# A change to a kernel

A Trainium2 kernel in raw Bass. Each change is traced through the code before it is run; then its result is given, and at the end why.

## The inputs

From the reference program:

~~~python
D_MODEL = 1024
BATCH = 1
SEQ = 256
DEPTH = 1
N_META = 16
RET_HEADS = 8
RET_QK_DIM = 128
RET_V_DIM = 128
RET_CHUNK = 128
ROPE_BASE = 10000.0
LRU_WIDTH = D_MODEL
LRU_BLOCKS = 4
LRU_BLOCK = LRU_WIDTH // LRU_BLOCKS
CONV_WIDTH = 4
LRU_C = 8.0
FFN_HIDDEN = ((8 * D_MODEL // 3 + 255) // 256) * 256
RET_QK = RET_HEADS * RET_QK_DIM
RET_V = RET_HEADS * RET_V_DIM
IN_COLS = 2 * RET_QK + 2 * RET_V + 2 * LRU_WIDTH + 2 * D_MODEL
NORM_EPS = 1e-6
CHUNK = 64
D_MIX = D_MODEL
D_MLSTM = D_MIX // 2
N_MLSTM_HEADS = 4
DH_MLSTM = D_MLSTM // N_MLSTM_HEADS
CONV_W = 4
D_GMLP = D_MIX - D_MLSTM
N_GMLP_GROUPS = 8
DG_GMLP = D_GMLP // N_GMLP_GROUPS
GMLP_BLOCK = 128
D_IN = 4 * D_MLSTM + 2 * N_MLSTM_HEADS + 2 * D_GMLP
N_EXPERT_GROUPS = 4
EXPERTS_PER_GROUP = 8
N_EXPERTS = N_EXPERT_GROUPS * EXPERTS_PER_GROUP
TOP_K = 2
D_FF_EXPERT = 512
MOE_BLOCK = 128
EPS = 1e-6
_drawn_inputs = setup_inputs
def setup_inputs(seed=0):
    out = dict(first_inputs(seed))
    for name, value in second_inputs(seed + 1).items():
        if name != "x":
            out[name + "_2"] = value
    return out
def setup_inputs(seed=0):
    import zlib
    import numpy as np
    out = dict(_drawn_inputs(seed))
    spreads = {}
    factors = {'lru_ba': 64.0,
     'lru_bx': 44.841,
     'b_igate_2': 64.0,
     'g_mlstm_out_2': 12.014,
     'g_gmlp_v_2': 49.28,
     'b_spatial_2': 64.0,
     'g_gmlp_out_2': 11.611,
     'b_router_group_2': 48.812,
     'b_router_expert_2': 24.703,
     'final_g_2': 8.382,
     'ffn_norm_w': 2.741,
     'norm2_g_2': 7.123}
    for name, (base, spread) in spreads.items():
        noise = np.random.default_rng([zlib.crc32(name.encode()), seed]).standard_normal(out[name].shape)
        drawn = base * np.exp(spread * noise) if base else spread * noise
        out[name] = __import__('jax').numpy.asarray(drawn.astype(out[name].dtype))
    for name, factor in factors.items():
        out[name] = (out[name] * factor).astype(out[name].dtype)
    return out
~~~

## The kernel

This version passes the check below. Parts that the changes do not touch are left out, as marked.

~~~python
from contextlib import ExitStack
import numpy as np
import concourse.bass as bass
from concourse import mybir
F32 = mybir.dt.float32
F32R = mybir.dt.float32r
ALU = mybir.AluOpType
ACT = mybir.ActivationFunctionType
AX = mybir.AxisListType
P = 128
D = 1024
KT = D // P
T = 256
NM = 16
TT = T + NM
# ... lines 16 to 24 left out
PAIRS = (20, 16)
RSZ = 2200
# ... lines 27 to 33 stand in the diff
    ang = (np.arange(TT, dtype=f)[:, None] * inv[None, :]).astype(f)
    cos, sin = np.cos(ang).astype(f), np.sin(ang).astype(f)
    cs = np.concatenate([cos, sin], axis=1)
# ... lines 37 to 69 left out
        self.sem, self.n = sem, 0
# ... lines 71 to 73 left out
SPAN = [(0, NM), (NM, P), (NM + P, P)]
NW = 3
N_YN, N_CH, N_FLAG, N_POS = 11, 34, 41, 53
PROJ = [("lru0", (0, 1, 2), (0, 1, 2), "DAD"), ("lru1", (0, 1, 2), (3, 4, 5), "DAD"),
# ... lines 78 to 98 left out
NAMES = [p[0] for p in PROJ]
# ... lines 100 to 118 left out
def build(nc, io, out):
    with ExitStack() as ctx:
        def sb(name, shape, dt=F32):
            return ctx.enter_context(nc.sbuf_tensor(name, shape, dt))
        def sem(name):
            return ctx.enter_context(nc.semaphore(name))
        ring = sb("ring", [P, NS, 4096])
        R = sb("R", [P, NREG, RSZ])
# ... lines 127 to 129 left out
        par = sb("par", [P, 160])
# ... lines 131 to 133 left out
        wr = sb("wr", [P, KT, 36])
        rb = sb("rb", [P, 36])
        bif = sb("bif", [4, 2])
        sml = R[:, 5, 2048:2176]
        c40 = sb("c40", [1, 40])
        psum = [ctx.enter_context(nc.psum_tensor(f"pb{i}", [P, 512], F32)) for i in range(8)]
# ... lines 140 to 147 left out
        wh8, wl8 = sb("wh8", [P, KT, 8], F32R), sb("wl8", [P, KT, 8], F32R)
# ... lines 149 to 157 left out
        X = reg(0, 2048, 2)
        prow = [R[:, 9, 0:128], R[:, 9, 128:256]]
        w_lru = R[:, 6:8, :].rearrange("p a b -> p (a b)")[:, 0:4096].rearrange("p (a g k n) -> p a g k n", a=2, g=4, k=2)
        XS = reg(2, 2048, 2)
# ... lines 162 to 165 left out
        vm = st[0:NM, 2:4, :].rearrange("p a b -> p (a b)")
# ... lines 167 to 176 left out
        gv, fg, fnw = R[:, 8, 896:1408], R[:, 9, 0:1024], R[:, 3, 0:1024]
        wsp = R[:, 1, 1024:2048].rearrange("p (g s) -> p g s", g=8)
        sq = reg(1)[:, 1024:2048].rearrange("p (a b) -> p a b", a=2)
        QK, qkT, cqT = reg(3, 2048, 2), R[:, 4, 0:8 * 259].rearrange("p (a b) -> p a b", a=8), reg(5, 2048, 8)
        VE = R[:, 6, 0:2 * 4 * 132].rearrange("p (t h d) -> p t h d", t=2, h=4)
        SO, UG = reg(7, 1024, 2), R[:, 7, 1024:2048].rearrange("p (a b) -> p a b", a=2)
        VG = reg(1, 1024, 2)
# ... lines 184 to 189 left out
        xT = ext[:, 12288:14336].rearrange("p (k t) -> p k t", k=8)
# ... lines 191 to 195 left out
        def gates2(i):
            return tmpb[:, i - 1, :]
        def prods(i):
            return st[:, i - 1, :]
        col, cuts = {}, []
        for page, names in enumerate((ROWS1, ROWS2)):
            at = 0
            for name, n in names:
                col[name] = page * P + at
                cuts.append((name, page, at, n))
                at += n
        assert [c for c in cuts if c[1] == 0][-1][2] + cuts[len(ROWS1) - 1][3] == P
# ... lines 208 to 215 stand in the diff
        s_ring = [sem(f"d_ring{i}") for i in range(NS + 4)]
        s_part, s_parT, s_lpad, s_spl, s_spa_ = (sem(n) for n in ("par_turned", "par_columns", "lru_pad", "splus", "splus_act"))
        s_sq, s_nv, s_np, s_xs, s_nt, s_nh, s_nl = (sem(n) for n in (
            "squares", "mean", "rstd", "x_scaled", "x_turned", "x_hi", "x_lo"))
        s_hi, s_lo, s_mm = sem("w_hi"), sem("w_lo"), sem("w_products")
        s_ea, s_ev = sem("out_by_act"), sem("out_by_dve")
# ... lines 222 to 224 left out
        s_hs, s_hd, s_ho, s_hc = (sem(n) for n in ("head_scores", "head_decayed", "head_out", "head_copied"))
        s_zt, s_zm, s_zh, s_zl = (sem(n) for n in ("z_turned", "z_product", "z_hi", "z_lo"))
        s_on, s_op, s_og = sem("o_mean"), sem("o_rstd"), sem("o_gated")
        s_gt, s_gh, s_gl = sem("go_turned"), sem("go_hi"), sem("go_lo")
# ... lines 229 to 234 stand in the diff
        s_wt, s_ws = sem("ws_turned"), sem("ws_masked")
        s_ms, s_md, s_me, s_mo, s_my = (sem(n) for n in ("m_scores", "m_weights", "m_exp", "m_out", "m_scaled"))
        s_vs, s_vn, s_vp, s_sp, s_gy = (sem(n) for n in ("vg_squares", "vg_dve", "vg_rstd", "spatial", "gated"))
        s_y, s_yp, s_yt, s_yh, s_yl = (sem(n) for n in ("y_dve", "y_rstd", "y_turned", "y_hi", "y_lo"))
# ... lines 239 to 249 left out
        for i, (_, _, kn, _, n) in enumerate(chunks):
# ... lines 251 to 256 left out
        USED, ACC, OUT = [], {}, {}
        n_mm, n_out, EA, EV = 0, {"A": 0, "D": 0}, [], []
        for p, (name, tiles, banks, by) in enumerate(PROJ):
# ... lines 260 to 274 left out
        def pieces_of(name):
            return PIECES[NAMES.index(name)]
# ... lines 277 to 306 left out
        def cut_view(t, c):
            _, _, kn, n = pieces[c]
            return t[:, c % NW, 0:kn * n].rearrange("p (k n) -> p k n", k=kn)
# ... lines 310 to 363 left out
        def gpsimd(e):
            def power(v, m=P):
                k = v.shape[-1]
                return e.tensor_tensor(v, v, desc[0:m, 37:37 + k], ALU.pow)
# ... lines 368 to 376 left out
            for dst, src in (
# ... lines 378 to 383 left out
                    (bif[:, 0:1], io["b_igate_2"].rearrange("a h -> h a")),
                    (bif[:, 1:2], io["b_fgate_2"].rearrange("a h -> h a"))):
                e.dma_start(dst, src).then_inc(s_c, 16)
            e.wait_ge(s_gm, 16)
# ... lines 388 to 396 stand in the diff
                             (fnw, io["final_norm_w"].rearrange("(a n) -> a n", a=1).partition_broadcast(P)[:, 0, :]),
                             (fg, io["final_g_2"].rearrange("(a n) -> a n", a=1).partition_broadcast(P)[:, 0, :])):
                e.dma_start(dst, src).then_inc(s_c2, 16)
            e.wait_ge(s_f1, 3)
# ... lines 401 to 406 left out
            power(gss).then_inc(s_yp, 1)
            e.wait_ge(s_y, 9)
            power(yss).then_inc(s_yp, 1)
# ... lines 410 to 418 stand in the diff
                    power(sml[:, 110 + i:111 + i]).then_inc(s_lp, 1)
# ... lines 420 to 425 left out
        def tensor(e):
            def turn(o, i, n):
                return e.transpose(o, i, ident[0:n, 0:n])
            def triple(o, x, kk, a, b, h, l, start, stop):
                e.matmul(o, x[0][:, kk, a:b], l, start=start, stop=False)
                e.matmul(o, x[1][:, kk, a:b], h, start=False, stop=False)
                return e.matmul(o, x[0][:, kk, a:b], h, start=False, stop=stop)
            def banks_free(p):
                if EA[p - 2] and p > 1:
                    e.wait_ge(s_ea, EA[p - 2])
                if EV[p - 2] and p > 1:
                    e.wait_ge(s_ev, EV[p - 2])
            def piece(name, c, x, whole):
                p = NAMES.index(name)
                _, tiles, banks, _ = PROJ[p]
                _, k0, kn, n = pieces[c]
                first, last = c == PIECES[p][0], c == PIECES[p][-1]
                h, l = cut_view(wh, c), cut_view(wl, c)
                e.wait_ge(s_lo, c + 1)
                for i, b in zip(tiles, banks):
                    a, m = SPAN[i]
                    a -= 0 if whole else NM
                    for k in range(kn):
                        t = triple(psum[b][0:m, 0:n], x, k0 + k, a, a + m, h[:, k, :], l[:, k, :], first and k == 0,
                                   last and k == kn - 1)
                    if last or i == tiles[-1]:
                        t.then_inc(s_mm, 1)
            def all_pieces(name, x, whole):
# ... lines 454 to 464 stand in the diff
                        at += m
                    t.then_inc(s_nt, 1)
            def turn4(b, src, j0):
                for j in (j0, j0 + 1):
                    for i in range(2):
                        t = turn(psum[b][:, (j - j0) * 256 + i * P:(j - j0) * 256 + (i + 1) * P],
                                 src[:, i, j * P:(j + 1) * P], P)
                return t
            e.wait_ge(s_x, 64)
            e.wait_ge(s_par, 16 * len(cuts))
# ... lines 475 to 481 stand in the diff
                for i in range(3):
                    e.wait_ge(*OUT[f"lru{c}", i])
                for k in range(4 * c, 4 * c + 4):
                    if k >= 2:
                        e.wait_ge(s_lruT, k - 1)
                    at = 0
                    for i in range(3):
                        m = SPAN[i][1]
                        src = (linm if i == 0 else lin[:, i - 1, :])[:, k * P:(k + 1) * P]
# ... lines 491 to 664 left out
            for q, c in enumerate(pieces_of("wo0")):
                piece("wo0", c, UA, False)
                if q == 0:
# ... lines 668 to 676 stand in the diff
                    e.wait_ge(*OUT[f"up{j}", i])
                    for k in range(nk):
                        t = turn(psum[1 + i][:, k * P:(k + 1) * P], prods(i)[:, k * P:(k + 1) * P], P)
                    t.then_inc(s_ft, 1)
            for j in range(7):
                if j < 6:
                    banks_free(NAMES.index(f"g{j}"))
# ... lines 684 to 721 stand in the diff
                for i in (1, 2):
                    e.wait_ge(*OUT[name, i])
# ... lines 724 to 780 left out
            def y_turn(half):
# ... lines 782 to 784 left out
                else:
                    e.wait_ge(s_y, N_YN)
                    e.wait_ge(s_yl, 2)
                for g in range(2):
# ... lines 789 to 800 stand in the diff
                    ws_turn(1)
                if q == 3:
# ... lines 803 to 809 stand in the diff
                    spatial(0)
# ... lines 811 to 817 stand in the diff
                else:
                    m_values(3)
                    y_turn(1)
# ... lines 821 to 839 stand in the diff
            e.wait_ge(s_c3, 32)
# ... lines 841 to 845 left out
            def experts(NQ):
                SEL, SWT, XG, YP, SW, HP, HT = expert_tiles()
# ... lines 848 to 906 left out
                def down(p, more):
                    e.wait_ge(s_ht, p + 1)
                    for n in range(2):
                        m = 6 * p + 4 + n
                        w = chunk_view(m)
                        e.wait_ge(*chunk_here(m))
                        if n:
                            g = p // 4 + 1
                            if more:
                                e.wait_ge(s_xgd, 4 * g + p % 4 + 1)
                            elif p:
                                e.wait_ge(s_ypd, p)
                        for k in range(4):
                            for j in range(2):
                                t = e.matmul(psum[3 - n][64 * j:64 * j + 64, :], HT[:, p % 2, k, 64 * j:64 * j + 64],
# ... lines 922 to 927 stand in the diff
                    if p:
# ... lines 929 to 956 left out
        def expert_tiles():
            SEL = R[:, 3, 0:2048].rearrange("p (z i n) -> p z i n", z=2, i=2)
# ... lines 959 to 965 left out
        def scalar(e):
            Copy = ACT.Copy
            def total(src, dst, m=P, w=D):
                return e.activation(square[0:m, 0:w], src, ACT.Square, accum_out=dst)
            state = [0]
            def hi():
                c = state[0]
                if c == len(pieces):
                    return
                state[0] += 1
                i, k, kn, n = pieces[c]
                if c == PIECES[i][0]:
                    e.wait_ge(*ring_turn(i))
                if c >= NW:
                    e.wait_ge(s_mm, USED[c - NW])
                e.activation(cut_view(wh, c), ring_view(i)[:, k:k + kn, :], Copy).then_inc(s_hi, 1)
# ... lines 982 to 991 stand in the diff
                e.dma_start(prow[page][at:at + n, :], par_rows(name)).then_inc(s_par, 16)
            e.wait_ge(s_x, 64)
            for i in range(3):
                m = SPAN[i][1]
                if i:
# ... lines 997 to 1003 stand in the diff
            e.activation(tmp8, tmp8, ACT.Ln).then_inc(s_spa_, 1)
# ... lines 1005 to 1021 left out
            def rot_copy(n):
                m, i = (NM, 0) if n in (6, 9) else (P, (1, 2, 1, 2, 1, 2, 0, 1, 2, 0)[n])
                c = (0, 0, 1, 1, 0, 0, 0, 1, 1, 1)[n]
                dst, a0 = (qT, SPAN[i][0] - NM) if n < 4 else (kT, SPAN[i][0])
# ... lines 1026 to 1030 left out
            def head_out(h):
# ... lines 1032 to 1035 left out
                for i in range(2):
                    if h:
                        e.wait_ge(s_hc, 3 * h)
                    e.activation(st[:, i, 256:384], psum[b][:, i * P:(i + 1) * P], ACT.Square,
# ... lines 1040 to 1050 stand in the diff
                hi()
            lin_out(0)
# ... lines 1053 to 1167 left out
            for q in range(4):
                hi()
                if q == 0:
                    for g in range(2, 4):
# ... lines 1172 to 1187 stand in the diff
                if j < 6:
                    for q, _ in enumerate(pieces_of(f"g{j}")):
# ... lines 1190 to 1200 stand in the diff
                    for _ in pieces_of(f"dn{j - 1}"):
                        hi()
# ... lines 1203 to 1228 stand in the diff
            e.wait_ge(s_rd, 2)
            e.activation(rows(2), rows(2), ACT.Exp, scale=-1.0).then_inc(s_ra, 1)
# ... lines 1231 to 1233 left out
            hi()
# ... lines 1235 to 1244 stand in the diff
            for i in range(2):
                e.wait_ge(*OUT["vg", i + 1])
                e.wait_ge(*((s_vs, 1) if i else (s_f1a, 4)))
# ... lines 1248 to 1254 left out
            hi()
# ... lines 1256 to 1262 stand in the diff
            hi()
            def y_hi(g, j0, b):
# ... lines 1265 to 1275 stand in the diff
                    y_hi(2, 0, 6)
# ... lines 1277 to 1287 stand in the diff
            e.wait_ge(s_rt_d, 29)
            e.activation(c1[:, 14:16], c1[:, 14:16], ACT.Exp).then_inc(s_rt_a, 1)
            def experts(NQ):
                SEL, SWT, XG, YP, SW, HP, HT = expert_tiles()
# ... lines 1292 to 1340 left out
        def vector(e):
            mult, add, sub = ALU.mult, ALU.add, ALU.subtract
            state = [0]
            def lo():
                c = state[0]
                if c == len(pieces):
                    return
                state[0] += 1
                i, k, kn, n = pieces[c]
                e.wait_ge(s_hi, c + 1)
                e.tensor_tensor(cut_view(wl, c), ring_view(i)[:, k:k + kn, :], cut_view(wh, c), sub).then_inc(s_lo, 1)
            def two(g, dst, src, b, sem_in, sem_out):
                e.wait_ge(sem_in, g + 1)
# ... lines 1354 to 1377 stand in the diff
            e.wait_ge(s_spa_, 1)
# ... lines 1379 to 1613 left out
            for q in range(4):
                lo()
                if q == 0:
                    for g in range(2, 4):
                        two(g, al[:, 2 * g:2 * g + 2, 0:T], ah[:, 2 * g:2 * g + 2, 0:T], (2, 5, 6, 7)[g], s_mh, s_ml)
# ... lines 1619 to 1634 stand in the diff
                if j < 6:
                    for q, _ in enumerate(pieces_of(f"g{j}")):
# ... lines 1637 to 1645 stand in the diff
                    for _ in pieces_of(f"up{j}"):
                        lo()
                    for i in (1, 2):
                        e.wait_ge(s_mm, ACC[f"up{j}", i])
# ... lines 1650 to 1688 stand in the diff
                e.wait_ge(s_qc, k // 2 + 1)
# ... lines 1690 to 1815 left out
            def y_lo(g, j0, b):
# ... lines 1817 to 1823 stand in the diff
            y_lo(1, 6, 5)
            e.wait_ge(*OUT["so", 2])
# ... lines 1826 to 1836 left out
            residual("o20", 0)
# ... lines 1838 to 1845 stand in the diff
            def step(op):
                op.then_inc(s_rt_d, route.up())
                e.wait_ge(s_rt_d, route.n)
            def both(c):
                return c1[:, c:c + 2]
            def wide(c, n):
# ... lines 1852 to 1859 stand in the diff
            d32 = desc[:, 0:32].rearrange("p (a n) -> p a n", a=1).broadcast_to([P, 2, 32])
            step(e.tensor_reduce(both(0), Lg, AX.X, ALU.max))
            step(e.tensor_tensor(G, Lg, wide(0, 4), sub))
# ... lines 1863 to 1925 left out
            def experts(NQ):
                SEL, SWT, XG, YP, SW, HP, HT = expert_tiles()
# ... lines 1928 to 1952 left out
                    e.tensor_scalar(XG[g % 2][:, k, :], psum[b][:, :], pc("norm2_g_2", k), None, mult).then_inc(s_xgd, 1)
# ... lines 1954 to 2026 left out
def kernel(**inputs):
# ... lines 2028 to 2030 left out
    arrays, io = {}, {}
# ... lines 2032 to 2035 left out
    for key, a in arrays.items():
        io[key[3:]] = nc.dram_tensor(key, a.shape, mybir.dt.from_np(a.dtype), kind="ExternalInput").ap()
# ... lines 2038 to 2041 left out
~~~

## The check

Each version is built for the chip and then run in the instruction-level simulator with its race detector on. The run must end, and the outputs must be finite and agree with the reference within bounds. A version can fail by a data race, a semaphore race, a deadlock, NaN or inf, wrong values, a read of memory that it has not written, or a refusal by the build. The simulator fills memory that was never written with NaN and refuses most reads of bytes that still belong to an earlier tile.

## Change 1, to the kernel above

~~~diff
--- before.py
+++ after.py
@@ -27,7 +27,7 @@
 NREG = 10
 ROWS1 = [("mix_norm_w", 8), ("conv_w", 32), ("conv_b", 8), ("lru_ba", 8), ("lru_bx", 8), ("lru_lambda", 8),
          ("ffn_norm_w", 8), ("norm1_g_2", 8), ("conv_qk_2", 32), ("norm2_g_2", 8)]
-ROWS2 = [("b_spatial_2", 8), ("g_mlstm_out_2", 4), ("g_gmlp_out_2", 4)]
+ROWS2 = [("b_spatial_2", 8), ("g_mlstm_out_2", 4), ("g_gmlp_out_2", 4), ("final_norm_w", 8)]
 def tables():
     f = np.float32
     inv = (f(10000.0) ** (-np.arange(0, 128, 2, dtype=f) / f(128))).astype(f)
@@ -208,8 +208,10 @@
         n_page2 = at
         def pc(name, i=0):
             return par[:, col[name] + i:col[name] + i + 1]
+        col["both_norms"] = P + n_page2
         def par_rows(name):
-            src = io[name].rearrange("a b -> (a b)") if len(io[name].shape) == 2 else io[name].rearrange("a b c -> (a b c)")
+            axes = ("a", "a b", "a b c")[len(io[name].shape) - 1]
+            src = io[name].rearrange(f"{axes} -> ({axes})")
             return src.rearrange("(r p) -> r p", p=P)
         s_desc, s_x, s_par, s_lru, s_c, s_dec = (sem(n) for n in ("d_desc", "d_x", "d_par", "d_lru", "d_c", "d_dec"))
         s_spa, s_c2, s_c3, s_out = (sem(n) for n in ("d_spa", "d_c2", "d_c3", "d_out"))
@@ -229,6 +231,7 @@
         s_m, s_mt, s_mh, s_ml = sem("mixed"), sem("mixed_turned"), sem("mixed_hi"), sem("mixed_lo")
         s_ft, s_fh, s_fl, s_h2 = (sem(n) for n in ("hidden_turned", "hidden_hi", "hidden_lo", "residual"))
         s_f1, s_f1a, s_f1p = sem("final_dve"), sem("final_squares"), sem("final_rstd")
+        s_dn, s_xn = sem("down_half"), sem("x_normed")
         s_w8h, s_w8l, s_gif, s_gia = sem("if_hi"), sem("if_lo"), sem("if_products"), sem("if_copied")
         s_qt, s_qc, s_cq, s_cs = sem("qk_turned"), sem("qk_copied"), sem("qk_conv"), sem("qk_silu")
         s_ra, s_rd, s_rc, s_rr = sem("rows_act"), sem("rows_dve"), sem("rows_turned"), sem("rows_columns")
@@ -388,9 +391,8 @@
             e.dma_start(reg(7)[:, 0:H1 * TT], io["dec"]).then_inc(s_dec, 16)
             e.wait_ge(s_on, 1)
             power(sml[:, 48:64]).then_inc(s_op, 1)
-            for i in (1, 2):
-                e.wait_ge(s_nv, 3 + i)
-                power(sml[:, i:i + 1]).then_inc(s_np, 1)
+            e.wait_ge(s_nv, 4)
+            power(sml[:, 1:3]).then_inc(s_np, 1)
             e.dma_start(wsp, io["w_spatial_2"][0].rearrange("g t s -> t g s")).then_inc(s_spa, 16)
             for dst, src in ((neg, io["neg"]), (tri, io["tri"]), (R[0:4, 8, 384:896], io["sel"][0:4, :]),
                              (gv, io["g_gmlp_v_2"].partition_broadcast(P)[:, 0, :]),
@@ -410,9 +412,8 @@
             e.wait_ge(s_y, N_YN)
             e.dma_start(tab, io["place"]).then_inc(s_c3, 16)
             e.dma_start(c40[:, :], io["blocks"]).then_inc(s_c3, 16)
-            for i in (1, 2):
-                e.wait_ge(s_nv, 5 + i)
-                power(sml[:, i:i + 1]).then_inc(s_np, 1)
+            e.wait_ge(s_nv, 5)
+            power(sml[:, 1:3]).then_inc(s_np, 1)
             def experts():
                 for i in range(2):
                     e.wait_ge(s_ln, 3 + 4 * i)
@@ -454,11 +455,11 @@
                 banks_free(NAMES.index(name))
                 for c in pieces_of(name):
                     piece(name, c, x, whole)
-            def norm_turn(r, tiles, scaled):
-                e.wait_ge(s_xs, scaled)
+            def norm_turn():
+                e.wait_ge(s_xs, 3)
                 for k in range(KT):
                     at = 0
-                    for i in tiles:
+                    for i in range(3):
                         m = SPAN[i][1]
                         src = (xsm if i == 0 else XS[:, i - 1, :])[:, k * P:(k + 1) * P]
                         t = turn(psum[k][:, at:at + m], src, m)
@@ -475,7 +476,7 @@
             turn(psum[6][:, 0:128], prow[0][0:P, :], P)
             turn(psum[6][:, 128:128 + n_page2], prow[1][0:n_page2, :], n_page2).then_inc(s_part, 1)
             e.wait_ge(s_parT, 1)
-            norm_turn(0, (0, 1, 2), 3)
+            norm_turn()
             e.wait_ge(s_nl, 8)
             UA, UB = (ah, al), (bh, bl)
             def lin_turn(c):
@@ -668,9 +669,16 @@
                     m_turn(1)
                 if q == 1:
                     e.wait_ge(s_ml, 4)
-            all_pieces("wo1", UA, False)
-            norm_turn(1, (1, 2), 5)
-            e.wait_ge(s_nl, 16)
+            def x_turn(name, j0, banks):
+                for i in (1, 2):
+                    e.wait_ge(*OUT[name, i])
+                turn4(banks[0], X, j0).then_inc(s_nt, 2)
+                turn4(banks[1], X, j0 + 2).then_inc(s_nt, 2)
+            banks_free(NAMES.index("wo1"))
+            for q, c in enumerate(pieces_of("wo1")):
+                piece("wo1", c, UA, False)
+                if q == 2:
+                    x_turn("wo0", 0, (2, 5))
             def hidden_turn(j):
                 nk = (512 if j < 5 else 256) // P
                 for i in (1, 2):
@@ -684,38 +692,60 @@
                     if j:
                         e.wait_ge(*OUT[f"g{j - 1}", 2])
                     for q, c in enumerate(pieces_of(f"g{j}")):
-                        piece(f"g{j}", c, UA, False)
+                        if j == 0:
+                            e.wait_ge(s_nl, (12, 12, 14, 16)[q])
+                        piece(f"g{j}", c, UB, False)
+                        if j == 0 and q == 0:
+                            x_turn("wo1", 4, (6, 7))
                         if j and q == 1:
                             hidden_turn(j - 1)
                 else:
                     hidden_turn(5)
+                def down(q, c, i, n, start, stop):
+                    h, l = cut_view(wh, c), cut_view(wl, c)
+                    return triple(psum[4 + 2 * i + n][:, :], UA, 4 * ((j - 1) % 2) + q, i * P, (i + 1) * P,
+                                  h[:, 0, n * 512:(n + 1) * 512], l[:, 0, n * 512:(n + 1) * 512], start, stop)
                 if j:
                     e.wait_ge(s_fl, 2 * j)
                     cs = pieces_of(f"dn{j - 1}")
+                if 0 < j < 6:
                     for q, c in enumerate(cs):
                         e.wait_ge(s_lo, c + 1)
-                        h, l = cut_view(wh, c), cut_view(wl, c)
                         for i in range(2):
                             for n in range(2):
-                                t = triple(psum[4 + 2 * i + n][:, :], UB, 4 * ((j - 1) % 2) + q, i * P, (i + 1) * P,
-                                           h[:, 0, n * 512:(n + 1) * 512], l[:, 0, n * 512:(n + 1) * 512],
-                                           j == 1 and q == 0, j == 6 and c == cs[-1])
+                                t = down(q, c, i, n, j == 1 and q == 0, False)
                         t.then_inc(s_mm, 1)
+                if j == 6:
+                    e.wait_ge(s_lo, cs[-1] + 1)
+                    for n in range(2):
+                        for q, c in enumerate(cs):
+                            for i in range(2):
+                                t = down(q, c, i, n, False, c == cs[-1])
+                            if n:
+                                t.then_inc(s_mm, 1)
+                        if n == 0:
+                            t.then_inc(s_dn, 1)
                 if j < 6:
                     if j:
                         e.wait_ge(s_fl, 2 * j)
                         e.wait_ge(*OUT[f"up{j - 1}", 2])
                     for c in pieces_of(f"up{j}"):
-                        piece(f"up{j}", c, UA, False)
+                        piece(f"up{j}", c, UB, False)
+            e.wait_ge(s_h2, 2)
+            turn4(2, X, 0).then_inc(s_nt, 2)
+            turn4(6, X, 2).then_inc(s_nt, 2)
             e.wait_ge(s_h2, 4)
-            norm_turn(2, (1, 2), 7)
-            e.wait_ge(s_nl, 24)
-            all_pieces("qk0", UA, False)
-            all_pieces("qk1", UA, False)
+            turn4(5, X, 4).then_inc(s_nt, 2)
+            turn4(7, X, 6).then_inc(s_nt, 2)
+            banks_free(NAMES.index("qk0"))
+            for q, c in enumerate(pieces_of("qk0")):
+                e.wait_ge(s_nl, 18 + 2 * q)
+                piece("qk0", c, UB, False)
+            all_pieces("qk1", UB, False)
             e.wait_ge(s_w8l, 1)
             for i in range(2):
                 for k in range(KT):
-                    t = triple(psum[2][:, 8 * i:8 * i + 8], UA, k, i * P, (i + 1) * P, wh8[:, k, :], wl8[:, k, :], k == 0,
+                    t = triple(psum[2][:, 8 * i:8 * i + 8], UB, k, i * P, (i + 1) * P, wh8[:, k, :], wl8[:, k, :], k == 0,
                                k == KT - 1)
             t.then_inc(s_gif, 1)
             for name in ("qk0", "qk1"):
@@ -789,12 +819,12 @@
                     turn4((2, 5)[g] if half else (6, 7)[g], Y, 4 * half + 2 * g).then_inc(s_yt, 1)
             banks_free(NAMES.index("ug"))
             for q, c in enumerate(pieces_of("ug")):
-                piece("ug", c, UA, False)
+                piece("ug", c, UB, False)
                 if q == 0:
                     gate_rows()
             banks_free(NAMES.index("vg"))
             for q, c in enumerate(pieces_of("vg")):
-                piece("vg", c, UA, False)
+                piece("vg", c, UB, False)
                 if q == 1:
                     ws_turn(0)
                 if q == 2:
@@ -803,7 +833,7 @@
                     rows_turned()
             banks_free(NAMES.index("vm"))
             for q, c in enumerate(pieces_of("vm")):
-                piece("vm", c, UA, False)
+                piece("vm", c, UB, False)
                 if q == 2:
                     m_scores(0)
                 if q == 3:
@@ -811,7 +841,7 @@
                     spatial(1)
             banks_free(NAMES.index("so"))
             for q, c in enumerate(pieces_of("so")):
-                piece("so", c, UA, False)
+                piece("so", c, UB, False)
                 if q < 3:
                     m_values(q)
                     m_scores(q + 1)
@@ -821,19 +851,24 @@
             e.wait_ge(s_yl, 2)
             banks_free(NAMES.index("o20"))
             for q, c in enumerate(pieces_of("o20")):
-                piece("o20", c, UB, False)
+                piece("o20", c, UA, False)
                 if q == 1:
                     y_turn(0)
                     e.wait_ge(s_yl, 4)
-            all_pieces("o21", UB, False)
-            e.wait_ge(s_yl, 4)
-            norm_turn(3, (1, 2), 9)
-            e.wait_ge(s_nh, 32)
+            banks_free(NAMES.index("o21"))
+            for q, c in enumerate(pieces_of("o21")):
+                piece("o21", c, UA, False)
+                if q == 2:
+                    e.wait_ge(s_yl, 4)
+                    x_turn("o20", 0, (2, 5))
+            x_turn("o21", 4, (6, 7))
+            e.wait_ge(s_nh, 28)
             e.wait_ge(s_c, 128)
-            for i in range(2):
-                for k in range(KT):
-                    t = e.matmul(psum[0][:, 64 * i:64 * i + 36], xT[:, k, i * P:(i + 1) * P], wr[:, k, :], start=k == 0,
-                                 stop=k == KT - 1)
+            for k in range(KT):
+                if k >= 4:
+                    e.wait_ge(s_nl, 21 + k)
+                for i in range(2):
+                    t = e.matmul(psum[i][:, 0:36], xT[:, k, i * P:(i + 1) * P], wr[:, k, :], start=k == 0, stop=k == KT - 1)
             t.then_inc(s_lg, 1)
             CH = st[:, 0, :].rearrange("p (a i n) -> p a i n", a=8, i=2)[:, 6]
             e.wait_ge(s_rt_d, N_CH)
@@ -922,6 +957,7 @@
                                              w[:, j, k, :], start=k == 0, stop=k == 3)
                         t.then_inc(s_ch, 1)
                 e.wait_ge(s_rt_d, N_POS)
+                e.wait_ge(s_xn, 2)
                 for p in range(NQ):
                     g = p // 4 + 1
                     more = g < NQ // 4
@@ -982,10 +1018,14 @@
             def two(g, dst, b, sem_in, sem_out):
                 e.wait_ge(sem_in, g % 4 + 1)
                 e.activation(dst, psum[b][:, :].rearrange("p (a b) -> p a b", a=2), Copy).then_inc(sem_out, 1)
-            def norm_hi(r, w, n, scale):
+            def norm_hi():
                 for k in range(KT):
-                    e.wait_ge(s_nt, 8 * r + k + 1)
-                    e.activation(ah[:, k, 0:n] if w is None else w[:, k, :], psum[k][:, 0:n], Copy,
+                    e.wait_ge(s_nt, k + 1)
+                    e.activation(ah[:, k, :], psum[k][:, 0:TT], Copy, scale=pc("mix_norm_w", k)).then_inc(s_nh, 1)
+            def x_hi(r, j0, b, dst, scale):
+                e.wait_ge(s_nt, 8 * r + j0 + 2)
+                for k in (j0, j0 + 1):
+                    e.activation(dst[:, k, :], psum[b][:, (k - j0) * T:(k - j0 + 1) * T], Copy,
                                  scale=pc(scale, k)).then_inc(s_nh, 1)
             e.dma_start(desc, io["desc"]).then_inc(s_desc, 16)
             for name, page, at, n in cuts[0::2]:
@@ -997,7 +1037,7 @@
                     e.wait_ge(s_sq, i)
                 total(xm if i == 0 else X[:, i - 1, :], sml[0:m, i:i + 1], m).then_inc(s_sq, 1)
             e.wait_ge(s_parT, 1)
-            norm_hi(0, None, TT, "mix_norm_w")
+            norm_hi()
             e.wait_ge(s_spl, 1)
             e.activation(tmp8, tmp8, ACT.Exp, scale=-1.0).then_inc(s_spa_, 1)
             e.wait_ge(s_spl, 3)
@@ -1040,11 +1080,12 @@
                                  accum_out=ssq[:, i, h:h + 1]).then_inc(s_hc, 1)
                 e.activation(O[:, :, h * P:(h + 1) * P], psum[b][:, 0:2 * P].rearrange("p (a b) -> p a b", a=2),
                              Copy).then_inc(s_hc, 1)
-            def gate_out(name, dst, c, func):
+            def gate_out(name, dst, c, func, scaled=False):
                 b = PROJ[NAMES.index(name)][2]
                 for i in (1, 2):
                     e.wait_ge(s_mm, ACC[name, i])
-                    e.activation(dst[:, i - 1, c * 512:(c + 1) * 512], psum[b[i - 1]][:, :], func).then_inc(s_ea, 1)
+                    e.activation(dst[:, i - 1, c * 512:(c + 1) * 512], psum[b[i - 1]][:, :], func,
+                                 scale=sml[:, i:i + 1] if scaled else 1.0).then_inc(s_ea, 1)
             for _ in range(NW):
                 hi()
             for q in range(4):
@@ -1172,16 +1213,18 @@
                         two(g, ah[:, 2 * g:2 * g + 2, 0:T], (2, 5, 6, 7)[g], s_mt, s_mh)
             for q in range(4):
                 hi()
+                if q == 2:
+                    x_hi(1, 0, 2, bh, "ffn_norm_w")
+                    x_hi(1, 2, 5, bh, "ffn_norm_w")
             for i in (1, 2):
                 e.wait_ge(*OUT["wo1", i])
                 e.wait_ge(s_sq, 2 + i)
                 total(X[:, i - 1, :], sml[:, i:i + 1]).then_inc(s_sq, 1)
-            norm_hi(1, None, T, "ffn_norm_w")
             def hidden_hi(j):
                 nk = (512 if j < 5 else 256) // P
                 for i in (1, 2):
                     e.wait_ge(s_ft, 2 * j + i)
-                    e.activation(bh[:, 4 * (j % 2):4 * (j % 2) + nk, (i - 1) * P:i * P],
+                    e.activation(ah[:, 4 * (j % 2):4 * (j % 2) + nk, (i - 1) * P:i * P],
                                  psum[1 + i][:, 0:nk * P].rearrange("p (a c) -> p a c", a=nk), Copy).then_inc(s_fh, 1)
             for j in range(7):
                 n = 512 if j < 5 else 256
@@ -1190,11 +1233,16 @@
                         if j and q == 1:
                             hidden_hi(j - 1)
                         hi()
+                        if j == 0 and q == 0:
+                            x_hi(1, 4, 6, bh, "ffn_norm_w")
+                            x_hi(1, 6, 7, bh, "ffn_norm_w")
+                    if j == 0:
+                        e.wait_ge(s_np, 4)
                     for i in (1, 2):
                         e.wait_ge(s_mm, ACC[f"g{j}", i])
                         if j:
                             e.wait_ge(*OUT[f"up{j - 1}", i])
-                        e.activation(gates2(i)[:, 0:n], psum[i - 1][:, 0:n], ACT.Silu).then_inc(s_ea, 1)
+                        e.activation(gates2(i)[:, 0:n], psum[i - 1][:, 0:n], ACT.Silu, scale=sml[:, i:i + 1]).then_inc(s_ea, 1)
                 else:
                     hidden_hi(5)
                 if j:
@@ -1203,26 +1251,33 @@
                 if j < 6:
                     for _ in pieces_of(f"up{j}"):
                         hi()
+            e.wait_ge(s_parT, 2)
+            for j0, b in ((0, 2), (2, 6), (4, 5), (6, 7)):
+                x_hi(2, j0, b, bh, "both_norms")
             for i in range(2):
-                e.wait_ge(s_h2, 2 * i + 2)
+                e.wait_ge(s_h2, 3 + i)
                 e.wait_ge(s_sq, 5)
                 if i:
                     e.wait_ge(s_f1a, 1)
                 total(X[:, i, :], sml[:, 108 + i:109 + i]).then_inc(s_f1a, 1)
-            for i in range(2):
-                e.wait_ge(s_f1, i + 1)
-                e.wait_ge(s_f1a, 2 + i)
-                total(XS[:, i, :], sml[:, 1 + i:2 + i]).then_inc(s_f1a, 1)
-            norm_hi(2, None, T, "norm1_g_2")
             e.wait_ge(s_c, 128)
             e.activation(wh8[:, :, :], wif, Copy).then_inc(s_w8h, 1)
             for c in range(2):
-                for _ in range(4):
+                for q in range(4):
                     hi()
+                    if c == 0 and q == 1:
+                        for i in range(2):
+                            e.wait_ge(s_f1, i + 1)
+                            e.wait_ge(s_f1a, 2 + i)
+                            total(XS[:, i, :], sml[:, 1 + i:2 + i]).then_inc(s_f1a, 1)
+                if c == 0:
+                    e.wait_ge(s_f1, 9)
                 e.wait_ge(s_mm, ACC[f"qk{c}", 1])
-                e.activation(QK[:, 0, c * 512:(c + 1) * 512], psum[3 * c][:, :], Copy).then_inc(s_ea, 1)
+                e.activation(QK[:, 0, c * 512:(c + 1) * 512], psum[3 * c][:, :], Copy, scale=sml[:, 1:2]).then_inc(s_ea, 1)
             e.wait_ge(s_gif, 1)
-            e.activation(sml[:, 112:128], psum[2][:, 0:16], Copy).then_inc(s_gia, 1)
+            for i in range(2):
+                t = e.activation(sml[:, 112 + 8 * i:120 + 8 * i], psum[2][:, 8 * i:8 * i + 8], Copy, scale=sml[:, 1 + i:2 + i])
+            t.then_inc(s_gia, 1)
             for g in range(4):
                 two(g, qkT[:, 2 * g:2 * g + 2, 3:259], (5, 6, 7, 5)[g], s_qt, s_qc)
             hi()
@@ -1235,10 +1290,10 @@
             hi()
             e.wait_ge(s_rd, 9)
             e.activation(rows(0), rows(0), ACT.Exp, scale=-1.0).then_inc(s_ra, 1)
-            gate_out("ug", UG, 0, ACT.Gelu_apprx_tanh)
-            for q in range(4):
-                hi()
-            gate_out("vg", VG, 0, ACT.Gelu_apprx_tanh)
+            gate_out("ug", UG, 0, ACT.Gelu_apprx_tanh, True)
+            for q in range(4):
+                hi()
+            gate_out("vg", VG, 0, ACT.Gelu_apprx_tanh, True)
             hi()
             e.wait_ge(s_cq, 32)
             e.activation(flat(cqT), flat(cqT), ACT.Silu).then_inc(s_cs, 1)
@@ -1256,7 +1311,7 @@
             for i in (1, 2):
                 e.wait_ge(s_mm, ACC["vm", i])
                 e.activation(VE[:, i - 1, :, 0:128], psum[i - 1][:, :].rearrange("p (h d) -> p h d", h=4),
-                             Copy).then_inc(s_ea, 1)
+                             Copy, scale=sml[:, i:i + 1]).then_inc(s_ea, 1)
             for q in range(3):
                 hi()
                 m_exp(q + 1)
@@ -1265,11 +1320,11 @@
                 e.wait_ge(s_yt, g + 1)
                 for j in (j0, j0 + 1):
                     s_ = pc("g_mlstm_out_2", j) if j < 4 else pc("g_gmlp_out_2", j - 4)
-                    t = e.activation(bh[:, j, :], psum[b][:, (j - j0) * 256:(j - j0 + 1) * 256], Copy, scale=s_)
+                    t = e.activation(ah[:, j, 0:T], psum[b][:, (j - j0) * 256:(j - j0 + 1) * 256], Copy, scale=s_)
                 t.then_inc(s_yh, 1)
             y_hi(0, 4, 2)
             y_hi(1, 6, 5)
-            gate_out("so", SO, 0, ACT.Sigmoid)
+            gate_out("so", SO, 0, ACT.Sigmoid, True)
             for q in range(4):
                 hi()
                 if q == 1:
@@ -1277,11 +1332,15 @@
                     y_hi(3, 2, 7)
             for q in range(4):
                 hi()
+            x_hi(3, 0, 2, xT, "norm2_g_2")
+            x_hi(3, 2, 5, xT, "norm2_g_2")
             for i in (1, 2):
                 e.wait_ge(*OUT["o21", i])
                 e.wait_ge(*((s_sq, 6) if i == 2 else (s_vs, 2)))
                 total(X[:, i - 1, :], sml[:, i:i + 1]).then_inc(s_sq, 1)
-            norm_hi(3, xT, T, "norm2_g_2")
+            e.wait_ge(s_np, 5)
+            for i in range(2):
+                e.activation(XS[:, i, :], X[:, i, :], Copy, scale=sml[:, 1 + i:2 + i]).then_inc(s_xn, 1)
             M = st[:, 0, :].rearrange("p (a i n) -> p a i n", a=8, i=2)
             e.wait_ge(s_rt_d, 3)
             e.activation(M[:, 1, :, 0:4], M[:, 0, :, 0:4], ACT.Exp).then_inc(s_rt_a, 1)
@@ -1354,24 +1413,32 @@
                 e.tensor_tensor(dst, psum[b][:, :].rearrange("p (a b) -> p a b", a=2), src, sub).then_inc(sem_out, 1)
             def mean(v, n):
                 return e.tensor_scalar(v, v, 1.0 / n, EPS, mult, add)
-            def norm_lo(r, n, scale):
+            def norm_lo():
                 for k in range(KT):
-                    e.wait_ge(s_nh, 8 * r + k + 1)
-                    e.scalar_tensor_tensor(al[:, k, 0:n], psum[k][:, 0:n], pc(scale, k), ah[:, k, 0:n], mult,
+                    e.wait_ge(s_nh, k + 1)
+                    e.scalar_tensor_tensor(al[:, k, :], psum[k][:, 0:TT], pc("mix_norm_w", k), ah[:, k, :], mult,
                                            sub).then_inc(s_nl, 1)
-            def norm_scale(n, i):
+            def x_lo(r, j0, b, scale):
+                e.wait_ge(s_nh, 8 * r + j0 + 2)
+                for k in (j0, j0 + 1):
+                    e.scalar_tensor_tensor(bl[:, k, :], psum[b][:, (k - j0) * T:(k - j0 + 1) * T], pc(scale, k), bh[:, k, :],
+                                           mult, sub).then_inc(s_nl, 1)
+            def norm_scale(i):
                 m = SPAN[i][1]
                 v = sml[0:m, i:i + 1]
-                e.wait_ge(s_sq, n)
+                e.wait_ge(s_sq, i + 1)
                 mean(v, D).then_inc(s_nv, 1)
-                e.wait_ge(s_np, n)
+                e.wait_ge(s_np, i + 1)
                 return e.tensor_scalar(xsm if i == 0 else XS[:, i - 1, :], xm if i == 0 else X[:, i - 1, :], v, None, mult)
             e.wait_ge(s_part, 1)
             e.tensor_copy(par[:, 0:128 + n_page2], psum[6][:, 0:128 + n_page2]).then_inc(s_parT, 1)
+            e.wait_ge(s_parT, 1)
+            e.tensor_tensor(par[:, P + n_page2:P + n_page2 + 8], par[:, col["final_norm_w"]:col["final_norm_w"] + 8],
+                            par[:, col["norm1_g_2"]:col["norm1_g_2"] + 8], mult).then_inc(s_parT, 1)
             for i in range(3):
-                norm_scale(i + 1, i).then_inc(s_xs, 1)
+                norm_scale(i).then_inc(s_xs, 1)
             e.wait_ge(s_parT, 1)
-            norm_lo(0, TT, "mix_norm_w")
+            norm_lo()
             e.memset(lruT[:, :, 0:3], 0.0).then_inc(s_lpad, 1)
             lam = par[:, col["lru_lambda"]:col["lru_lambda"] + 8]
             e.scalar_tensor_tensor(tmp8, lam, -1.0, lam, mult, ALU.max).then_inc(s_spl, 1)
@@ -1619,16 +1686,16 @@
             residual("wo0", 0)
             for q in range(4):
                 lo()
+                if q == 2:
+                    x_lo(1, 0, 2, "ffn_norm_w")
+                    x_lo(1, 2, 5, "ffn_norm_w")
             residual("wo1", 1)
-            for i in (1, 2):
-                norm_scale(3 + i, i).then_inc(s_xs, 1)
-            norm_lo(1, T, "ffn_norm_w")
             def hidden_lo(j):
                 nk = (512 if j < 5 else 256) // P
                 for i in (1, 2):
                     at = (slice(None), slice(4 * (j % 2), 4 * (j % 2) + nk), slice((i - 1) * P, i * P))
                     e.wait_ge(s_fh, 2 * j + i)
-                    e.tensor_tensor(bl[at], psum[1 + i][:, 0:nk * P].rearrange("p (a c) -> p a c", a=nk), bh[at],
+                    e.tensor_tensor(al[at], psum[1 + i][:, 0:nk * P].rearrange("p (a c) -> p a c", a=nk), ah[at],
                                     sub).then_inc(s_fl, 1)
             for j in range(7):
                 n = 512 if j < 5 else 256
@@ -1637,9 +1704,14 @@
                         if j and q == 1:
                             hidden_lo(j - 1)
                         lo()
+                        if j == 0 and q == 0:
+                            x_lo(1, 4, 6, "ffn_norm_w")
+                            x_lo(1, 6, 7, "ffn_norm_w")
+                            e.wait_ge(s_sq, 5)
+                            mean(sml[:, 1:3], D).then_inc(s_nv, 1)
                 else:
                     hidden_lo(5)
-                if j:
+                if 0 < j < 6:
                     for _ in pieces_of(f"dn{j - 1}"):
                         lo()
                 if j < 6:
@@ -1650,39 +1722,52 @@
                         e.wait_ge(*OUT[f"g{j}", i])
                         if j:
                             e.wait_ge(s_ft, 2 * (j - 1) + i)
-                        e.tensor_tensor(prods(i)[:, 0:n], gates2(i)[:, 0:n], psum[1 + i][:, 0:n], mult).then_inc(s_ev, 1)
-            e.wait_ge(s_mm, ACC["dn5"])
-            for i in range(2):
-                for c in range(2):
+                        e.scalar_tensor_tensor(prods(i)[:, 0:n], psum[1 + i][:, 0:n], sml[:, i:i + 1], gates2(i)[:, 0:n], mult,
+                                               mult).then_inc(s_ev, 1)
+            for c in range(2):
+                e.wait_ge(*((s_mm, ACC["dn5"]) if c else (s_dn, 1)))
+                for i in range(2):
                     v = X[:, i, c * 512:(c + 1) * 512]
                     e.tensor_tensor(v, v, psum[4 + 2 * i + c][:, :], add).then_inc(s_h2, 1)
-            s1, ss = sml[:, 108:110], sml[:, 1:3]
-            e.wait_ge(s_c2, 96)
-            for i in range(2):
-                e.wait_ge(s_h2, 2 * i + 2)
-                e.tensor_tensor(XS[:, i, :], X[:, i, :], fnw, mult).then_inc(s_f1, 1)
-            e.wait_ge(s_f1a, 2)
-            mean(s1, D).then_inc(s_f1, 1)
-            e.wait_ge(s_f1p, 1)
-            e.wait_ge(s_f1a, 4)
-            e.tensor_tensor(ss, ss, s1, mult).then_inc(s_f1, 1)
-            e.wait_ge(s_f1, 4)
-            e.tensor_tensor(ss, ss, s1, mult).then_inc(s_f1, 1)
-            e.wait_ge(s_f1, 5)
-            mean(ss, D).then_inc(s_f1, 1)
-            for i in range(2):
-                e.tensor_scalar(X[:, i, :], XS[:, i, :], s1[:, i:i + 1], None, mult).then_inc(s_f1, 1)
-            e.wait_ge(s_f1p, 2)
-            for i in range(2):
-                e.tensor_scalar(XS[:, i, :], XS[:, i, :], s1[:, i:i + 1], ss[:, i:i + 1], mult, mult).then_inc(s_xs, 1)
-            norm_lo(2, T, "norm1_g_2")
+            x_lo(2, 0, 2, "both_norms")
+            x_lo(2, 2, 6, "both_norms")
+            lo()
+            x_lo(2, 4, 5, "both_norms")
+            lo()
+            x_lo(2, 6, 7, "both_norms")
             e.wait_ge(s_w8h, 1)
             e.tensor_tensor(wl8[:, :, :], wif, wh8[:, :, :], sub).then_inc(s_w8l, 1)
+            s1, ss = sml[:, 108:110], sml[:, 1:3]
+            def scales(q):
+                if q == 0:
+                    e.wait_ge(s_c2, 96)
+                    for i in range(2):
+                        e.wait_ge(s_h2, 3 + i)
+                        e.tensor_tensor(XS[:, i, :], X[:, i, :], fnw, mult).then_inc(s_f1, 1)
+                    e.wait_ge(s_f1a, 2)
+                    mean(s1, D).then_inc(s_f1, 1)
+                if q == 2:
+                    e.wait_ge(s_f1p, 1)
+                    e.wait_ge(s_f1a, 4)
+                    e.tensor_tensor(ss, ss, s1, mult).then_inc(s_f1, 1)
+                    e.wait_ge(s_f1, 4)
+                    e.tensor_tensor(ss, ss, s1, mult).then_inc(s_f1, 1)
+                    e.wait_ge(s_f1, 5)
+                    mean(ss, D).then_inc(s_f1, 1)
+                    for i in range(2):
+                        e.tensor_scalar(X[:, i, :], XS[:, i, :], s1[:, i:i + 1], None, mult).then_inc(s_f1, 1)
+                if q == 3:
+                    e.wait_ge(s_f1p, 2)
+                    e.tensor_tensor(ss, ss, s1, mult).then_inc(s_f1, 1)
             for c in range(2):
-                for _ in range(4):
+                for q in range(4):
                     lo()
+                    if c == 0:
+                        scales(q)
+                if c == 0:
+                    e.wait_ge(s_f1, 9)
                 e.wait_ge(s_mm, ACC[f"qk{c}", 2])
-                e.tensor_copy(QK[:, 1, c * 512:(c + 1) * 512], psum[1 + 3 * c][:, :]).then_inc(s_ev, 1)
+                e.tensor_scalar(QK[:, 1, c * 512:(c + 1) * 512], psum[1 + 3 * c][:, :], ss[:, 1:2], None, mult).then_inc(s_ev, 1)
             e.memset(qkT[:, :, 0:3], 0.0).then_inc(s_one, 1)
             e.memset(VE[:, :, :, 128:129], 1.0).then_inc(s_one, 1)
             def conv_qk(k):
@@ -1817,7 +1902,7 @@
                 e.wait_ge(s_yh, g + 1)
                 for j in (j0, j0 + 1):
                     s_ = pc("g_mlstm_out_2", j) if j < 4 else pc("g_gmlp_out_2", j - 4)
-                    t = e.scalar_tensor_tensor(bl[:, j, :], psum[b][:, (j - j0) * 256:(j - j0 + 1) * 256], s_, bh[:, j, :],
+                    t = e.scalar_tensor_tensor(al[:, j, 0:T], psum[b][:, (j - j0) * 256:(j - j0 + 1) * 256], s_, ah[:, j, 0:T],
                                                mult, sub)
                 t.then_inc(s_yl, 1)
             y_lo(0, 4, 2)
@@ -1838,8 +1923,13 @@
             for q in range(4):
                 lo()
             residual("o21", 1)
-            for i in (1, 2):
-                norm_scale(5 + i, i).then_inc(s_xs, 1)
+            for j0, b in ((4, 6), (6, 7)):
+                e.wait_ge(s_nt, 24 + j0 + 2)
+                for k in (j0, j0 + 1):
+                    e.tensor_scalar(xT[:, k, :], psum[b][:, (k - j0) * T:(k - j0 + 1) * T], pc("norm2_g_2", k), None,
+                                    mult).then_inc(s_nl, 1)
+            e.wait_ge(s_sq, 7)
+            mean(sml[:, 1:3], D).then_inc(s_nv, 1)
             L = st[:, 1, 0:72].rearrange("p (i n) -> p i n", i=2)
             M = st[:, 0, :].rearrange("p (a i n) -> p a i n", a=8, i=2)
             route = Tally(s_rt_d)
@@ -1852,8 +1942,9 @@
                 return c1[:, c:c + 2].unsqueeze(2).broadcast_to([P, 2, n])
             e.wait_ge(s_c, 128)
             e.wait_ge(s_lg, 1)
-            step(e.tensor_tensor(L[:, :, :], psum[0][:, 0:128].rearrange("p (i n) -> p i n", i=2)[:, :, 0:36],
-                                 rb[:, :].rearrange("p (a n) -> p a n", a=1).broadcast_to([P, 2, 36]), add))
+            e.wait_ge(s_np, 5)
+            e.scalar_tensor_tensor(L[:, 0, :], psum[0][:, 0:36], sml[:, 1:2], rb[:, :], mult, add)
+            step(e.scalar_tensor_tensor(L[:, 1, :], psum[1][:, 0:36], sml[:, 2:3], rb[:, :], mult, add))
             Lg, Le = L[:, :, 0:4], L[:, :, 4:36]
             G, E4 = M[:, 0, :, 0:4], M[:, 1, :, 0:4]
             dg4 = desc[:, 32:36].rearrange("p (a n) -> p a n", a=1).broadcast_to([P, 2, 4])
~~~

### Trace

1. Hunks in order.
 - `ROWS2` gains `final_norm_w` (8 rows). `col["both_norms"]` is added and `par_rows` takes 1-D inputs. New semaphores are `s_dn` and `s_xn`.
 - gpsimd: two pairs of `power` calls become two calls on `sml[:,1:3]`, waiting for `s_nv` 4 and 5.
 - tensor: `norm_turn` runs only once, and `x_turn`/`turn4` turn raw X into banks 2, 5, 6, 7. The FFN reads UB, hidden goes to UA, dn5 is split by column half, the mLSTM projections read UB, o20/o21 read UA, and the logits use banks 0 and 1.
 - scalar: `x_hi`, scales in the evacuations, XS written with `s_xn`.
 - vector: `x_lo`, `both_norms`, `scales(q)`, scaled products, logits by `scalar_tensor_tensor`.

2. Parameters. ROWS2 sums to 8+4+4+8 = 24, so `n_page2` is 24. `both_norms` is at 152..159, and `par` has 160 columns, so it fits exactly. The 1-D pattern is "a -> (a)". The wait is `16 * len(cuts)`, so it grows with the list. Vector writes 152:160 after `s_parT` 1 and raises it to 2. Scalar waits for 2 before `x_hi(2,...)`; vector's `x_lo(2,...)` waits for `s_nh`, which follows that wait. Whether `tmp8` lies in `par` is in left-out lines.

3. `s_nt`. Norm: 8. wo0: 10, 12. wo1: 14, 16. After dn5: 18, 20, 22, 24. o20: 26, 28. o21: 30, 32. `x_hi(r,j0)` waits for 8r+j0+2: 10, 12, 14, 16, then 18..24, then 26, 28; vector waits for 30 and 32. All match, banks included: (0,2),(2,6),(4,5),(6,7) against `turn4(2,X,0)`, `(6,X,2)`, `(5,X,4)`, `(7,X,6)`. The increment is 2 on a transpose. The Trainium skill's overview says compute semaphores go by 1; no printed wait needs an odd value between, so only acceptance of the amount stays open.

4. `s_nh`: 8, 16, 24, 28; tensor waits for 28. `s_nl`: 8, 16, 24, then four xT writes to 28; tensor waits for 21+k, so 25 for k=4 and 28 for k=7. g0 waits for 12, 12, 14, 16 with two k rows a piece; qk0 waits for 18+2q. Both cover the rows read.

5. Does the wo1/g0 stretch deadlock? With NW=3, wo1's hi calls make wo1[3], g0[0], g0[1], g0[2]. At q=2 hi waits for wo1[2] used, then `x_hi` waits for `s_nt` 10. Tensor issues those turns right after wo1[2], needing only `residual("wo0", 0)`, which vector does before this loop. wo1[3] needs lo from q=0. In g0, hi makes g0[3] after g0[0]; tensor then turns banks 6 and 7, waiting for OUT of wo1. Vector reaches that residual after its four lo calls. No cycle.

6. Banks and buffers there. Tensor has waited for `s_ml` 4, so 2, 5, 6, 7 are free of the mixed turns. The first turns read X columns 0:512 while the wo1 residual writes 512:1024. bh is written while wo1 reads UA. Hidden then enters UA after `s_ft`, behind wo1, and the skill's tensor page says matmuls complete in program order. `down` takes banks 6 and 7 after `s_nl` 16.

7. rstd. Vector waits for `s_sq` 5, mean raises `s_nv` to 4, `power` raises `s_np` to 4. Scalar waits for 4 before Silu; vector's product waits for OUT of g0, behind that. r is a row factor, so silu(r·g)·(r·u) is the old value.

8. dn5. Entering j=6, pieces d0, d1, a0 (qk0's first) are converted. Tensor waits for lo of d1, does n=0 on banks 4 and 6, raises `s_dn`, then n=1 on 5 and 7 with two `s_mm` increments, the same count as before. Vector adds 4 and 6 meanwhile: disjoint banks. `s_h2` 2 frees bank 6, and 4 frees 5 and 7. Bank 2 held hidden(5), closed by `s_fl` 12.
 Scalar's two hi calls (a1, a2) need d0 and d1 used. Vector dropped two lo calls at j=6 and has two between the `x_lo` calls, so the count holds.

9. `scales`. `s_f1` goes 1, 2 (XS), 3, 4, 5, 6, 7, 8 (X), 9. Scalar's XS totals at q=1 wait for `s_f1` 1 and 2, raised in vector's q=0 step, which needs `s_f1a` 2, raised earlier by scalar. Vector q=2 needs hi at scalar q=2, after the totals, and `s_f1a` 4. No cycle. X is overwritten at 7 and 8: tensor's turns are closed through `s_nh` 24, scalar's total through `s_f1a` 2. The final ss is rstd·s1, the factor the old XS carried, and `both_norms` carries the weights. Both engines wait for `s_f1` 9 before QK.

10. gif. Bank 2 is written after `s_w8l`, which vector raises after its last `x_lo`, so bank 2 is drained. Two copies share one increment on the last; the skill's PSUM page gives ScalarE a strict FIFO. Later gates, vm and so use `sml[:,1:3]`. The next printed write is scalar's o21 total, behind `gate_out("so")`. Whether `gss` or `yss` shares these columns is in left-out lines.

11. y_hi/y_lo fill ah/al `0:T`; so reads UB, o20/o21 read UA. Banks 2 and 5 are free at `s_yl` 2, and 6 and 7 at `s_yl` 4. `x_turn("o20")` waits for a residual that vector does before the o21 lo calls; scalar's `x_hi(3)` comes after the last hi. No cycle. xT is now written while o21 reads UA; xT is a slice of `ext`, whose relation to ah/al is left out. If xT overlay the bh/bl side the swap would make it safe; that cannot be checked.

12. Logits. With k outside, two open groups in one bank would clear each other's written-bits; here i picks bank 0 or 1, each with its own start, so sums hold. Vector waits for `s_lg` and `s_np` 5, and one `step` remains, so `N_CH` and `N_POS` hold. `s_nv` 5 needs `s_sq` 7, counted 6 and 7. One PSUM tensor input each with pointer scalars is legal.

13. XS for the experts: scalar writes after `s_np` 5, tensor waits for `s_xn` 2 before the piece loop. XS's earlier readers finished before `s_f1` 9. Left-out waiters on `s_xs` or old `s_np` values cannot be seen.

14. Weighing. Every printed count, bank and cycle closes. The riskiest new access is the bank 6 turn at `s_h2` 2, closed by the c-outer residual and the n-outer dn5. What remains lies in unseen aliases (`ext`, `tmp8`, `ah`) and the increment by 2. The forecast is a pass.

Verdict before the run: it passes the check (chance of passing: 75 in 100).

### Result

The version passed the check. It also gave the right result on a Trainium2 chip.

## Why change 1 passed

A near version failed with a data race:

~~~text
PsumBankConflict: PSUM bank conflict (core 0): DVE READ(pb2) and the earlier Activation READ(pb2) both use PSUM bank 2, partitions 0-31, and nothing orders them: the earlier instruction is Activation instruction #225 and engine DVE is only synchronized with Activation instructions through #224.
Prior Instruction I-2679 : ACT Activation out=[dt.float32r@bh_set+256:[[2048, 128], [1, 256]]] in=[dt.float32@pb2_set+256:[[512, 128], [1, 256]], 0, dt.float32@par_set+73:[[160, 128], [1, 1]], 0] func=ActivationFunctionType.Copy  update:S[x_hi]++1
[cut]
~~~

From that version to this one:

~~~diff
--- before.py
+++ after.py
@@ -1420,6 +1420,6 @@
                                            sub).then_inc(s_nl, 1)
             def x_lo(r, j0, b, scale):
+                e.wait_ge(s_nh, 8 * r + j0 + 2)
                 for k in (j0, j0 + 1):
-                    e.wait_ge(s_nh, 8 * r + k + 1)
                     e.scalar_tensor_tensor(bl[:, k, :], psum[b][:, (k - j0) * T:(k - j0 + 1) * T], pc(scale, k), bh[:, k, :],
                                            mult, sub).then_inc(s_nl, 1)
~~~

The place that could most easily have broken is the bank shared by two k rows. `turn4` puts two k rows of X in one PSUM bank, and `x_hi` and `x_lo` both read it. ScalarE makes two reads and raises `s_nh` after each; VectorE then reads the same bank. The line that keeps them apart is `e.wait_ge(s_nh, 8 * r + j0 + 2)` ahead of the k loop: VectorE starts only when both ScalarE reads are done.

The near version waited for `8 * r + k + 1` inside the loop. For r=1, k=0 that is 9, which only the first ScalarE read has to meet. The second raises `s_nh` to 10. It reads `pb2_set+256` with scale `par_set+73`: `ffn_norm_w` starts at column 72, so this is k=1. VectorE was ordered only through instruction 224, while 225 still used bank 2. The columns differ, the bank does not.

The deciding rule is in the message, and the PSUM page agrees: two engines may not use one bank and quadrant together, reads against reads included. `norm_lo` may keep its `k + 1` wait, since there each k has its own `psum[k]`. The near version on a chip: not run. By the page it would risk a collision error and wrong data.

The trace in hindsight. The forecast was right. The recounts of `s_nt`, `s_nh`, `s_nl`, `s_f1` and the dn5 order hold. But step 4 checked the totals of `s_nh` and never asked whether `x_lo` can read a bank while `x_hi` reads its other half. So step 14's "Every printed count, bank and cycle closes" went beyond what had been tested, and it named the bank 6 turn as the main risk.

Steps 2, 10, 11 and 13 left doubts on left-out lines: `tmp8`, `gss`/`yss`, `ext`, and waiters on `s_xs` and `s_np`. The passing run and the right chip result settle these for this version, along with the increment by 2 of step 3.

To carry over. When a change packs two sub-tiles into one PSUM bank that ScalarE and VectorE both read, check that the second engine waits for the first engine's last read of the bank, not just for the read of its own columns.
